# A change to a kernel

A Trainium2 kernel in raw Bass. Each change is traced through the code before it is run; then its result is given, and at the end why.

## The inputs

From the reference program:

~~~python
D_MODEL = 2048
BATCH = 1
SEQ = 256
DEPTH = 1
DEC_BATCH = 8
DEC_SEQ = 8
PAST_LEN = 2048
PAGE_SIZE = 128
HEAD_DIM = 64
ATTN_WIDTH = D_MODEL // 2
N_HEADS_A = ATTN_WIDTH // HEAD_DIM
N_KV_HEADS = 4
GQA = N_HEADS_A // N_KV_HEADS
KV_WIDTH = N_KV_HEADS * HEAD_DIM
CMP_BLOCK = 32
CMP_STRIDE = 16
SEL_BLOCK = 64
SEL_TOPK = 16
WINDOW = 512
SEL_Q_BLOCK = 32
WIN_Q_BLOCK = 128
NUM_BUCKETS = 32
MAX_DISTANCE = 128
SSM_WIDTH = D_MODEL // 4
SSM_GROUP = 16
SSM_GROUPS = SSM_WIDTH // SSM_GROUP
SSM_STATE = 64
GMLP_WIDTH = D_MODEL // 4
GMLP_GROUPS = 4
GMLP_GROUP_DIM = GMLP_WIDTH // GMLP_GROUPS
CHUNK = 128
MIX_WIDTH = ATTN_WIDTH + SSM_WIDTH + GMLP_WIDTH
IN_SPLITS = (ATTN_WIDTH, 6 * KV_WIDTH, 3 * N_HEADS_A, SSM_WIDTH, GMLP_WIDTH, GMLP_WIDTH)
IN_WIDTH = ATTN_WIDTH + 6 * KV_WIDTH + 3 * N_HEADS_A + SSM_WIDTH + 2 * GMLP_WIDTH
MOE_GROUPS = 4
EXPERTS_PER_GROUP = 4
N_EXPERTS = MOE_GROUPS * EXPERTS_PER_GROUP
INNER_TOP_K = 2
D_EXPERT = D_MODEL // 4
EPS = 1e-6
~~~

The reference program's inputs, by name, type and shape:

~~~text
x_prompt: float32 [1, 256, 2048]
x_sample: float32 [8, 8, 2048]
cache_kv_cmp: float32 [160, 1, 128, 4, 2, 64]
cache_kv_sel: float32 [160, 1, 128, 4, 2, 64]
cache_kv_win: float32 [8, 1, 512, 4, 2, 64]
state_ssm_re: float32 [8, 1, 32, 64]
state_ssm_im: float32 [8, 1, 32, 64]
page_table: int32 [8, 16]
rel_bias: float32 [32, 16]
norm_mix: float32 [1, 2048]
w_in: float32 [1, 2048, 4144]
qk_norm: float32 [1, 4, 64]
cmp_pos: float32 [1, 2, 32, 64]
cmp_w1: float32 [1, 2, 2048, 64]
cmp_w2: float32 [1, 2, 64, 64]
ssm_a_re: float32 [1, 32, 64]
ssm_a_im: float32 [1, 32, 64]
ssm_log_dt: float32 [1, 32]
ssm_b_re: float32 [1, 32, 64, 16]
ssm_b_im: float32 [1, 32, 64, 16]
ssm_c_re: float32 [1, 32, 16, 64]
ssm_c_im: float32 [1, 32, 16, 64]
ssm_d: float32 [1, 512]
ssm_glu_w: float32 [1, 512, 512]
ssm_glu_b: float32 [1, 512]
gmlp_norm: float32 [1, 512]
gmlp_ws: float32 [1, 4, 128, 128]
gmlp_bs: float32 [1, 4, 128]
out_norm: float32 [1, 2048]
w_out: float32 [1, 2048, 2048]
norm_ffn: float32 [1, 2048]
router_group_w: float32 [1, 2048, 4]
router_group_b: float32 [1, 4]
router_expert_w: float32 [1, 4, 2048, 4]
router_expert_b: float32 [1, 4, 4]
expert_w1: float32 [1, 16, 2048, 512]
expert_w3: float32 [1, 16, 2048, 512]
expert_w2: float32 [1, 16, 512, 2048]
~~~

## The kernel

This version passes the check below. Parts that the changes do not touch are left out, as marked.

~~~python
from contextlib import ExitStack
import numpy as np
import concourse.bass as bass
from concourse import mybir
F32 = mybir.dt.float32
F32R = mybir.dt.float32r
I32 = mybir.dt.int32
ALU = mybir.AluOpType
ACT = mybir.ActivationFunctionType
AX_X = mybir.AxisListType.X
P = 128
D = 2048
KT = D // P
SEQ, NB, NS = 256, 8, 8
NTS = NB * NS
T = SEQ + NTS
# ... lines 17 to 21 left out
HD, NQ, NKV, G = 64, 16, 4, 4
# ... lines 23 to 29 left out
O_Q, O_KV, O_GATE, O_U, O_UG, O_VG = 0, 1024, 2560, 2608, 3120, 3632
# ... lines 31 to 43 left out
def constants():
# ... lines 45 to 79 left out
    at, off = {}, 0
    for k, a in c.items():
        pack[:a.shape[0], off:off + a.shape[1]] = a
        at[k] = (off, a.shape[0], a.shape[1])
# ... lines 84 to 93 left out
def view(ap, *dims):
    return bass.AP(ap.tensor, ap.offset, [list(ap.ap[0])] + [list(d) for d in dims])
def dram(ap, offset, *dims):
    return bass.AP(ap.tensor, offset, [list(d) for d in dims])
class Chain:
    def __init__(self, eng, sem, base=0):
        self.eng, self.sem, self.base, self.n = eng, sem, base, 0
# ... lines 101 to 104 left out
    def wait(self, n=None):
        self.eng.wait_ge(self.sem, self.base + (self.n if n is None else n))
    def link(self, ins):
        self.mark(ins)
        self.wait()
# ... lines 110 to 141 left out
def phase_norm_in(nc, m, io):
    with ExitStack() as ctx:
# ... lines 144 to 148 left out
        rms = ctx.enter_context(nc.sbuf_tensor("norm_rms", [P, 3], F32))
        rstd = ctx.enter_context(nc.sbuf_tensor("norm_rstd", [P, 3], F32))
        tps = ctx.enter_context(nc.psum_tensor("norm_tps", [P, 4, 512], F32))
# ... lines 152 to 183 left out
        def _(dve):
# ... lines 185 to 187 left out
            dve.tensor_copy(m.feat[:], tps[:, 0, :NFEAT]).then_inc(feat_ready, 1)
            dve.wait_ge(bias_done, 1)
            dve.tensor_copy(brow[:, :512], tps[:NQ, 3, :]).then_inc(brow_ready, 1)
            dve.tensor_copy(brow[:, 512:], tps[:NQ, 0, P:P + LB - 512]).then_inc(brow_ready, 1)
# ... lines 192 to 213 left out
        def _(pe):
# ... lines 215 to 221 left out
            pe.matmul(tps[:NQ, 0, P:P + LB - 512], m.tab[:], C("bias_onehot")[:, 512:], start=True, stop=True).then_inc(bias_done, 1)
# ... lines 223 to 273 left out
    def chunk(i, c, last=False):
# ... lines 275 to 287 left out
def stream_act(act, z, copy_out):
# ... lines 289 to 292 left out
    act.sem_inc(z.used, 4)
# ... lines 294 to 299 left out
def phase_project(nc, m, io):
    with ExitStack() as ctx:
# ... lines 302 to 309 left out
        def _(sp):
            sp.dma_start(io["bias_rep"], dram(io["bias_rows"], D0 - 2 * P + 1, (0, P), (LB, NQ), (1, TRI))).then_inc(m.rep_out, 16)
# ... lines 312 to 321 left out
        def _(dve):
            def copy_out(i, c):
# ... lines 324 to 328 left out
                dve.tensor_tensor(m.proj[:NTS, 2, bass.ds((2 * i + c) * PCH, PCH)], acc[c][2][:NTS, :PCH], second[c][:], ALU.add).then_inc(free_v, 1)
            dve.sem_inc(free_v, 2)
            stream_dve(dve, z, copy_out)
        @block.scalar
        def _(act):
# ... lines 334 to 336 left out
            act.sem_inc(free_a, 2)
# ... lines 338 to 376 left out
def phase_compress(nc, m, io):
    kv_flat = NKV * 2 * HD
    with ExitStack() as ctx:
# ... lines 380 to 386 left out
        tps, zps, kps, vps = psm("cmp_tps", [P, 4, 512]), psm("cmp_zps", [P, 2, 512]), psm("cmp_kps", [P, 512]), psm("cmp_vps", [P, 512])
        n_ = lambda n: m.sem("cmp_" + n)
# ... lines 389 to 392 left out
        squared, sum_made, rooted, k_step = n_("squared"), n_("sum_made"), n_("rooted"), n_("k_step")
# ... lines 394 to 399 left out
        def _(sp):
            for t in range(2):
                sp.dma_start(dram(io["p_kv_cmp"], t * P * kv_flat, (kv_flat, P), (1, kv_flat)),
                             m.proj[:, t, O_KV:O_KV + kv_flat]).then_inc(m.p_cmp_out, 16)
            m.store(sp, dram(io["s_kv_cmp"], 0, (kv_flat, NTS), (1, kv_flat)), m.proj[:NTS, 2, O_KV:O_KV + kv_flat])
# ... lines 405 to 420 left out
        def _(pe):
# ... lines 422 to 425 left out
            def turn(q, kv):
                for g in range(q.tiles):
                    out = bank(q.first[kv] + g)
                    for c in range(4):
                        h, j = divmod(4 * g + c, q.tiles)
                        pair = q.pages[:, j, (h * 2 + kv) * P:(h * 2 + kv + 1) * P]
                        mm = pe.transpose(out[:, c * P:(c + 1) * P], pair, m.const("by_pair"))
                    mm.then_inc(turned, 1)
            def turn_heads(q, t):
                r = ROWS[t]
                pe.wait_ge(pairs_ready, t + 1)
                for g in range(4):
                    out = bank(q.heads + g)
                    for c in range(3):
                        mm = pe.transpose(out[:, c * P:c * P + r], view(hw[:r, 2 * (3 * g + c), :], (1, P)), m.const("ident")[:r, :r])
# ... lines 441 to 464 left out
            def key_sums(s, q):
                pe.wait_ge(squared, s + 1)
                pe.matmul(kps[:, :2 * q.blocks], m.const("half_ones"), ksq[:, :2 * q.blocks], start=True, stop=True).then_inc(sum_made, 1)
            pe.wait_ge(m.cmp_w_in, 16 * 7)
            for kv in range(2):
                for n in range(16):
                    col = FEAT_AT["cmp_pos"][0] + kv * 16 + n
                    half = (n // 8) ^ kv
                    mm = pe.matmul(kps[kv * HD:kv * HD + HD, 0:1], m.w1[:, kv, n % 8, half * HD:half * HD + HD],
                                   m.feat[:, col:col + 1], start=(n == 0), stop=(n == 15))
# ... lines 475 to 507 left out
        def _(dve):
# ... lines 509 to 530 left out
            def head_squares(t):
                r = ROWS[t]
                q = m.proj[:r, t, O_Q:O_Q + AW]
                k = view(m.proj[:r, t, O_KV + kv_flat:O_KV + kv_flat + 1], (kv_flat, 2), (2 * HD, NKV), (1, HD))
                v.mark(dve.tensor_tensor(view(hw[:r, 0, :], (1, AW)), q, q, ALU.mult))
                v.link(dve.tensor_tensor(view(hw[:r, NQ, :], (NKV * HD, 2), (HD, NKV), (1, HD)), k, k, ALU.mult))
                dve.tensor_reduce(ssq[:r, t, :], hw[:r], AX_X, ALU.add).then_inc(head_sum, 1)
                dve.wait_ge(head_sum, t + 1)
            def head_pairs(t):
                r = ROWS[t]
                q = view(m.proj[:r, t, O_Q:], (HD, NQ), (1, HD))
                k = view(m.proj[:r, t, O_KV + kv_flat:O_KV + kv_flat + 1], (kv_flat, 2), (2 * HD, NKV), (1, HD))
# ... lines 543 to 545 left out
                v.mark(dve.tensor_tensor(q, q, view(rstd[:r, t, :], (1, NQ), (0, HD)), ALU.mult))
                v.link(dve.tensor_tensor(k, k, view(rstd[:r, t, NQ:], (NKV, 2), (1, NKV), (0, HD)), ALU.mult))
                if t:
                    dve.wait_ge(turned, seqs[HEADS_IN[t - 1]].heads + 4)
                for p in range(2):
                    v.mark(dve.tensor_tensor(view(hw[:r, 8 * p, :], (HD, 2), (2 * HD, G), (1, HD)),
                                             view(m.proj[:r, t, O_Q + p * 512:], (G * HD, 2), (HD, G), (1, HD)),
                                             view(m.qkg[:r, 0, :], (0, 2), (0, G), (1, HD)), ALU.mult))
                v.link(dve.tensor_tensor(view(hw[:r, NQ, :], (KVW, 2), (HD, NKV), (1, HD)), k, gain_k, ALU.mult))
                v.link(dve.tensor_tensor(k, k, gain_k, ALU.mult))
                dve.sem_inc(pairs_ready, 1)
# ... lines 557 to 580 left out
        def _(act):
# ... lines 582 to 594 left out
            def root(s, q):
                n = 2 * q.blocks
                act.wait_ge(sum_made, s + 1)
# ... lines 598 to 605 left out
            for s, q in enumerate(seqs):
# ... lines 607 to 621 left out
                if s == 6:
                    for t in range(3):
                        r = ROWS[2 - t]
                        g = m.proj[:r, 2 - t, O_GATE:O_GATE + 48]
# ... lines 626 to 629 left out
def load_sample_rows(eng, m, io, half, b, kv, wrows, wsem, rows, sem, turned=None, free=None):
# ... lines 631 to 641 left out
def phase_prompt_attention(nc, m, io):
    steps = [(t, h) for t in range(2) for h in range(NKV)]
    kv_flat = NKV * 2 * HD
    with ExitStack() as ctx:
# ... lines 646 to 652 left out
        osw, oc = sb("pa_osw", [P, 2, G * HD]), sb("pa_oc", [P, G * HD])
        S = ctx.enter_context(nc.psum_tensor("pa_S", [P, 4, 512], F32))
        X = ctx.enter_context(nc.psum_tensor("pa_X", [P, 512], F32))
        tps = ctx.enter_context(nc.psum_tensor("pa_tps", [P, 2, 512], F32))
        O = ctx.enter_context(nc.psum_tensor("pa_O", [P, 512], F32))
        bias_tri = sb("pa_bias", [P, NQ, 2 * P])
        near = sb("bias_new_keys", [P, NS])
        A, bt, t1 = sb("s5_small", [P, 16, ST]), sb("s5_b_part", [P, 2, ST, SC]), sb("s5_power_part", [P, 2, ST, CH // 2])
        qz = sb("pa_q_padded", [P, NQ, 2 * P])
        n_ = lambda n: m.sem("pa_" + n)
# ... lines 663 to 675 left out
        def _(sp):
            sp.wait_ge(m.rep_out, 16)
            sp.dma_start(bias_tri[:], dram(io["bias_rep"], P - 1, (NQ * TRI - 1, P), (TRI, NQ), (1, 2 * P))).then_inc(tri_in, 16)
            sp.dma_start(io["gate_rows"], m.proj[:NTS, 2, O_GATE:O_GATE + 48]).then_inc(gate_out, 16)
            for i in range(NS):
                to = slice(i, P, NS)
                sp.dma_start(m.bias_win[to, :], dram(io["bias_rows"], NS - 1 - i, (LB, NQ), (1, WIN))).then_inc(bias_in, 16)
                sp.dma_start(near[to, :], dram(io["bias_rows"], D0 - i, (LB, NQ), (1, NS))).then_inc(bias_in, 16)
                sp.dma_start(m.bias_cmp[to, NC_S - 7:], dram(io["bias_rows"], D0 - 97 - i, (LB, NQ), (16, 7))).then_inc(bias_in, 16)
            sp.wait_ge(gate_out, 16)
            for i in range(NS):
                for br in range(3):
                    sp.dma_start(m.gate_s[i:P:NS, br, :],
                                 dram(io["gate_rows"], i * 48 + br * NQ, (1, NQ), (48 * NS, NB))).then_inc(gate_in, 16)
            load_late_inputs(sp, m, io)
            for t in range(3):
                r = ROWS[t]
                if t < 2:
                    for out, br in ((io["p_kv_sel"], 1), (io["p_kv_win"], 2)):
                        o = O_KV + br * kv_flat
                        m.store(sp, dram(out, t * P * kv_flat, (kv_flat, P), (1, kv_flat)), m.proj[:, t, o:o + kv_flat])
                else:
                    o = O_KV + kv_flat
                    m.store(sp, dram(io["s_kv_sel"], 0, (kv_flat, NTS), (1, kv_flat)), m.proj[:NTS, 2, o:o + kv_flat])
                    for b in range(NB):
                        m.store(sp, dram(io["s_kv_win"], (b * WIN + WIN - NS) * kv_flat, (kv_flat, NS), (1, kv_flat)),
                                m.proj[b * NS:b * NS + NS, 2, o + kv_flat:o + 2 * kv_flat])
            m.store(sp, dram(io["s_kv_win"], 0, (WIN * kv_flat, NB), (1, (WIN - NS) * kv_flat)),
                    dram(io["cache_kv_win"], NS * kv_flat, (WIN * kv_flat, NB), (1, (WIN - NS) * kv_flat)))
            k_in, v_in, wk_in, wv_in = m.row_in
            load_sample_rows(sp, m, io, 0, 0, 0, m.wkrows, wk_in, m.krows, k_in)
            sp.wait_ge(gate_in, 16 * 3 * NS)
        @block.tensor
        def _(pe):
# ... lines 710 to 728 left out
            for i, (t, h) in enumerate(steps):
# ... lines 730 to 733 left out
                for j, (br, kt) in enumerate(groups(t)):
# ... lines 735 to 737 left out
                    for g in range(G):
                        if br:
                            mm = pe.transpose(tps[:, n % 2, g * P:(g + 1) * P], lg[i % 2][:, br - 1, g, kt * P:(kt + 1) * P], m.const("ident"))
                        else:
                            mm = pe.transpose(tps[:nc_, n % 2, g * P:(g + 1) * P], lc[i][:, g, :nc_], m.const("ident"))
# ... lines 743 to 748 left out
                for g in range(G):
                    pe.matmul(X[:, 256 + g * HD:256 + (g + 1) * HD], pTc[:nc_, g * P:(g + 1) * P],
                              m.vc_p[:nc_, h * HD:(h + 1) * HD], start=True, stop=True)
                    for br in (1, 2):
                        for kt in range(t + 1):
                            v = O_KV + br * kv_flat + h * 2 * HD + HD
                            mm = pe.matmul(O[:, (br - 1) * 256 + g * HD:(br - 1) * 256 + (g + 1) * HD],
                                           pT[:, (br - 1) * 2 + kt, g * P:(g + 1) * P], m.proj[:, kt, v:v + HD],
# ... lines 757 to 759 left out
        def _(dve):
# ... lines 761 to 776 left out
            def logits_and_maxima(i):
# ... lines 778 to 786 left out
                dve.sem_inc(logits_read, 1)
# ... lines 788 to 794 left out
            for i, (t, h) in enumerate(steps):
# ... lines 796 to 800 left out
                gates = view(m.proj[:, t, O_GATE + h * G:], (NQ, 3), (1, G))
# ... lines 802 to 804 left out
                o = m.proj[:, t, O_Q + h * G * HD:O_Q + (h + 1) * G * HD]
                v.mark(dve.tensor_tensor(view(osw[:, 0, :], (HD, 2 * G), (1, HD)), view(O[:], (HD, 2 * G), (1, HD)), view(fac[:, 4:], (1, 2 * G), (0, HD)), ALU.mult))
                v.link(dve.tensor_tensor(view(oc[:], (HD, G), (1, HD)), view(X[:, 256:], (HD, G), (1, HD)), view(fac[:], (1, G), (0, HD)), ALU.mult))
                v.link(dve.tensor_tensor(oc[:], oc[:], osw[:, 0, :], ALU.add))
                dve.tensor_tensor(o, oc[:], osw[:, 1, :], ALU.add).then_inc(o_read, 1)
# ... lines 810 to 816 left out
            dve.wait_ge(bias_in, 16 * 3 * NS)
            dve.tensor_copy(m.bias_cmp[:, :NC_S - 7], view(m.bias_win[:, 100:101], (0, NC_S - 7)))
            dve.tensor_tensor(view(m.bias_new[:, 0, :], (NS, NB * NB), (1, NS)), view(m.const("own_seq"), (NS, NB * NB), (1, NS)),
                              view(near[:], (0, NB * NB), (1, NS)), ALU.add)
# ... lines 821 to 858 left out
class Turned:
    def __init__(self, order, turned0, v0, a0):
        self.at, self.order = {}, order
        self.v0, self.a0 = v0, a0
        done = {"v": v0, "a": a0}
        for i, (name, eng) in enumerate(order):
            done[eng] = done[eng] + 1
            self.at[name] = (i, eng, turned0 + (i + 1), done[eng])
    def bank(self, name):
        return self.at[name][0] % 2
    def turned(self, name):
        return self.at[name][2]
    def wait_stored(self, pe, sems, name):
        i, eng, _, n = self.at[name]
        pe.wait_ge(sems[eng], n)
    def wait_bank(self, pe, sems, name):
        i = self.at[name][0]
# ... lines 876 to 888 left out
def phase_sample_attention(nc, m, io):
    kv_flat = NKV * 2 * HD
    NK = PAST + NTS
    with ExitStack() as ctx:
# ... lines 893 to 902 left out
        osum, oc = sb("sa_out", [P, HD]), sb("sa_cmp_out", [P, HD])
        psm = lambda n, sh: ctx.enter_context(nc.psum_tensor(n, sh, F32))
        tps, S, X, O = psm("sa_tps", [P, 2, 512]), psm("sa_S", [P, 4, 512]), psm("sa_X", [P, 512]), psm("sa_O", [P, 512])
        n_ = lambda n: m.sem("sa_" + n)
        k_in, v_in, wk_in, wv_in = m.row_in
        pages_used, wrows_used = n_("pages_used"), n_("wrows_used")
        q_ready, x_ready, turned, stored_v, stored_a = n_("q_ready"), n_("x_ready"), n_("turned"), n_("stored_v"), n_("stored_a")
        win_ready, early_read, neg_c, neg_w, neg_s = n_("win_ready"), n_("early_read"), n_("neg_c"), n_("neg_w"), n_("neg_s")
# ... lines 911 to 917 stand in the diff
        STEP = len(SA_NOW + SA_NEXT + SA_LAST + SA_CMP)
        KEYS_AT = len(SA_NOW + SA_NEXT)
        def load_keys(eng, half, b, free=None):
            load_sample_rows(eng, m, io, half, b, 0, wkrows, wk_in, krows, k_in, turned, free)
        def load_values(eng, half, b):
            load_sample_rows(eng, m, io, half, b, 1, wvrows, wv_in, vrows, v_in)
# ... lines 924 to 929 left out
                load_values(eng, half, b)
            eng.wait_ge(pages_used, NB - 1)
            load_values(eng, half, NB - 1)
        @block.gpsimd
        def _(pool):
            load_all(pool, 1)
# ... lines 936 to 945 stand in the diff
            def turn(g, name, tiles):
                g.wait_bank(pe, stored, name)
                for c, (src, w) in enumerate(tiles):
                    mm = pe.transpose(tps[:w, g.bank(name), c * P:(c + 1) * P], src, I)
                mm.then_inc(turned, 1)
            def arrived(b, sems, n):
# ... lines 952 to 973 left out
            def compressed(b):
                pe.matmul(X[:, 128:128 + NBLK], pTc[:], m.const("overlap"), start=True, stop=True).then_inc(u_ready, 1)
# ... lines 976 to 978 left out
                pe.matmul(X[:, 192:192 + NBLK], m.const("sum_group"), U[:], start=True, stop=True).then_inc(score_ready, 1)
            def step(b, more, before):
# ... lines 981 to 992 left out
                new_v = lambda br: view(m.proj[:NTS, 2, O_KV + br * kv_flat + HD:], (2 * HD, NKV), (1, HD))
# ... lines 994 to 996 left out
                if more:
                    turn_keys(b + 1, g)
                    pe.wait_ge(sel_read, b + 1)
# ... lines 1000 to 1002 left out
                pe.wait_ge(o_done, b + 1)
# ... lines 1004 to 1018 left out
                pe.matmul(O[:, :KVW], pT[:NTS, NPG * P:], new_v(1), start=False, stop=True).then_inc(o_ready, 1)
# ... lines 1020 to 1036 left out
        def copy_turned(eng, copy, g, name):
            _, e, n, _ = g.at[name]
# ... lines 1039 to 1064 left out
        def _(dve):
            def set_q(b):
                for hh in range(2):
                    r0 = hh * HD
                    dve.tensor_copy(view(qb[r0:r0 + HD, 0, hh * 32:], (64, 2), (NS, G), (1, NS)),
                                         view(m.qkT[r0:r0 + HD, 0, bass.ds(b * NS + 2 * P, NS)], (G * T, 2), (T, G), (1, NS)))
# ... lines 1071 to 1093 left out
            def compressed_output(b):
                dve.wait_ge(oc_ready, b + 1)
                for h in range(NKV):
                    r = slice(h * 32, h * 32 + 32)
                    cp = dve.tensor_scalar(oc[r, :], S[r, 1, h * HD:(h + 1) * HD], gb[r, 0:1], None, ALU.mult)
                cp.then_inc(oc_read, 1)
            def step(b, more):
# ... lines 1101 to 1106 left out
                dve.tensor_tensor(sc[:], X[:, 192:192 + NBLK], m.const("sel_keep"), ALU.mult).then_inc(score_read, 1)
                dve.wait_ge(score_read, b + 1)
                v.link(dve.tensor_tensor(sc[:], sc[:], m.const("sel_force"), ALU.add))
# ... lines 1110 to 1126 left out
                dve.scalar_tensor_tensor(out=Ls[:, PAST:], in0=X[:, 320:320 + NTS], scalar=SCALE,
                                         in1=m.bias_new[:, bass.ds(b, 1), :].rearrange("p a b -> p (a b)"), op0=ALU.mult, op1=ALU.add).then_inc(sel_read, 1)
                v.wait()
                dve.wait_ge(sel_read, b + 1)
# ... lines 1131 to 1144 left out
                dve.wait_ge(o_ready, b + 1)
                dve.wait_ge(oc_read, b + 1)
                dve.wait_ge(o_out, b * 16 + 16)
                for part, col, before in ((2, 1, oc), (1, 2, osum)):
                    for h in range(NKV):
# ... lines 1150 to 1152 left out
                        if part == 1 and h == NKV - 1:
                            ins.then_inc(o_done, 1)
# ... lines 1155 to 1158 left out
                dve.wait_ge(o_done, b + 2)
# ... lines 1160 to 1162 left out
            dve.sem_inc(o_done, 1)
# ... lines 1164 to 1180 left out
        def _(act):
# ... lines 1182 to 1186 left out
            def store_o(b):
                act.wait_ge(o_done, b + 2)
                act.dma_start(io["o_rows"][bass.ds(b, 1)].rearrange("b p d -> p (b d)"), osum[:]).then_inc(o_out, 16)
# ... lines 1190 to 1198 left out
            act.sem_inc(o_out, 16)
# ... lines 1200 to 1208 left out
ST = SG * SN // P
CH = 16
# ... lines 1211 to 1227 left out
def state_arguments(dve, v, m, A, dt_exp, v_arg):
    AR, AI = m.feat[:, FEAT_AT["ssm_a_re"][0]:][:, :ST], m.feat[:, FEAT_AT["ssm_a_im"][0]:][:, :ST]
    ldt, tt, ts = m.s5_ldt, dve.tensor_tensor, dve.tensor_scalar
# ... lines 1231 to 1237 left out
    v.link(dve.scalar_tensor_tensor(out=A[:, 6, :], in0=A[:, 7, :], scalar=-TWO_PI_HI, in1=A[:, 6, :], op0=ALU.mult, op1=ALU.add))
    v.link(dve.scalar_tensor_tensor(out=A[:, 6, :], in0=A[:, 7, :], scalar=-TWO_PI_LO, in1=A[:, 6, :], op0=ALU.mult, op1=ALU.add))
    v.link(ts(A[:, 2, :], A[:, 6, :], 3.1415925, -3.1415925, ALU.min, ALU.max))
    v.link(dve.scalar_tensor_tensor(out=A[:, 7, :], in0=A[:, 2, :], scalar=-1.0, in1=A[:, 2, :], op0=ALU.mult, op1=ALU.min))
# ... lines 1242 to 1246 left out
def state_inputs(dve, v, m, A, bt, dt_exp, sin_made):
    AR, AI = m.feat[:, FEAT_AT["ssm_a_re"][0]:][:, :ST], m.feat[:, FEAT_AT["ssm_a_im"][0]:][:, :ST]
    a2, ai2, braw, tt, ts = m.s5_a, m.s5_ai, m.s5_b, dve.tensor_tensor, dve.tensor_scalar
# ... lines 1250 to 1271 left out
def state_powers(dve, v, m, A, t1):
    a2, ai2, pw, jump, jump_i = m.s5_a, m.s5_ai, m.s5_pw, m.s5_jump, m.s5_jump_i
    tt, ts = dve.tensor_tensor, dve.tensor_scalar
# ... lines 1275 to 1289 left out
    last = [view(pw[:, ri, 0, CH - 1:], (CH, ST)) for ri in range(2)]
    for k in range(4):
        v.mark(dve.tensor_copy(jump[:, k, 0, :], last[0]))
        v.mark(dve.tensor_copy(jump[:, k, 1, :], last[0]))
        v.mark(dve.tensor_copy(jump_i[:, k, 0, :], last[1]))
        v.mark(ts(jump_i[:, k, 1, :], last[1], -1.0, None, ALU.mult))
        if k < 3:
            new, tmp = A[:, 14, :], A[:, 15, :]
            nxt = [A[:, 4 + 2 * (k % 2), :], A[:, 5 + 2 * (k % 2), :]]
            v.mark(tt(new, last[0], last[0], ALU.mult))
            v.mark(tt(tmp, last[1], last[1], ALU.mult))
            v.link(tt(nxt[1], last[0], last[1], ALU.mult))
            v.mark(tt(nxt[0], new, tmp, ALU.subtract))
            v.link(ts(nxt[1], nxt[1], 2.0, None, ALU.mult))
            last = nxt
# ... lines 1305 to 1316 left out
def phase_s5(nc, m, io):
    with ExitStack() as ctx:
# ... lines 1319 to 1323 left out
        uT, H = sb("s5_uT", [P, 4, T]), sb("s5_H", [P, 2, ST, T])
        h0 = sb("s5_h0", [P, 2, NB, ST])
        a2, ai2, pw, jump, jump_i = m.s5_a, m.s5_ai, m.s5_pw, m.s5_jump, m.s5_jump_i
        parts = sb("s5_parts", [P, 2, 4, 4, CH * (CH - 1)])
        t1, t2 = (view(parts[:, 1, 2 * x, 0, 0:1], (ST * CH, 2), (CH, ST), (1, CH)) for x in range(2))
# ... lines 1329 to 1331 left out
        y, yg, sg = sb("s5_y", [P, 4, T]), sb("s5_yg", [P, 4, T]), sb("s5_sig", [P, 4, T])
        tps = ctx.enter_context(nc.psum_tensor("s5_tps", [P, 4, 512], F32))
        yps = ctx.enter_context(nc.psum_tensor("s5_yps", [P, 4, 512], F32))
        n_ = lambda n: m.sem("s5_" + n)
        v_step = n_("v_step")
        bx_ready, cx_ready, ct_turned, ct_stored, turned, stored, x_made, x_stored = n_("bx_ready"), n_("cx_ready"), n_("ct_turned"), n_("ct_stored"), n_("turned"), n_("stored"), n_("x_made"), (n_("x_stored_v"), n_("x_stored_a"))
        init, pool_step, s_done, recurred, parts_made = n_("sample_ready"), n_("pool_step"), n_("sample_done"), n_("recurred"), n_("parts_made")
        y_made, y_ready, gelu, z_made, sig, sq_ready = n_("y_made"), n_("y_ready"), n_("gelu"), n_("z_made"), n_("sig"), n_("sq_ready")
        n_ready, n_high = n_("norm_ready"), n_("norm_high")
        sum_made, rms, ends_ready, ends_turned, ends_stored = n_("sum_made"), n_("rms"), n_("ends_ready"), n_("ends_turned"), n_("ends_stored")
        block = ctx.enter_context(nc.Block())
# ... lines 1343 to 1348 stand in the diff
            m.store(sp, dram(io["p_ssm_re"], 0, (P, ST), (1, P)), endrow[:ST, 2, :])
            m.store(sp, dram(io["p_ssm_im"], 0, (P, ST), (1, P)), endrow[ST:2 * ST, 2, :])
        N_IN = 16 * 9
        @block.tensor
        def _(pe):
            pe.wait_ge(in_done, N_IN)
            I = m.const("ident")
            n = 0
            for t in range(3):
                if n >= 4:
                    pe.wait_ge(stored, n - 3)
                for k in range(4):
                    mm = pe.transpose(tps[:, n % 4, k * P:k * P + ROWS[t]], m.proj[:ROWS[t], t, O_U + k * P:O_U + (k + 1) * P], I[:ROWS[t], :ROWS[t]])
# ... lines 1362 to 1372 left out
            for j in range(2 * ST):
# ... lines 1374 to 1377 left out
                pe.matmul(x_bank(j)[:, :T], BT[r, ri, i // 4, :], uT[r, i // 4, :], start=True, stop=True).then_inc(x_made, 1)
# ... lines 1379 to 1388 left out
            for q in range(4):
                for ri in range(2):
                    for r0 in range(0, P, 32):
                        pe.matmul(yps[r0:r0 + 32, q, :T], CT[:, ri, q, r0:r0 + 32], H[:, ri, 4 * q + r0 // 32, :], start=(ri == 0), stop=False)
# ... lines 1393 to 1396 left out
            for q in range(4):
                pe.wait_ge(parts_made, 4 * (q + 1))
                for x in range(4):
                    for r0 in range(0, P, 32):
                        mm = pe.matmul(view(yps[r0:r0 + 32, q, 1:], (CH, CH), (1, CH - 1)), CT[:, x // 2, q, r0:r0 + 32],
                                       view(parts[:, q % 2, x, r0 // 32, :], (CH - 1, CH), (1, CH - 1)), start=False, stop=(x == 3))
                mm.then_inc(y_made, 1)
            pe.wait_ge(y_ready, 4)
            pe.wait_ge(gelu, 4)
            for mo in range(4):
                for k in range(4):
# ... lines 1408 to 1417 stand in the diff
                ri, i = divmod(j, ST)
                act.wait_ge(x_made, j + 1)
                act.copy(H[:, ri, i, :], x_bank(j)[:, :T]).then_inc(x_stored[1], 1)
            for ri in range(2):
                act.wait_ge(ct_turned, ri + 1)
                act.copy(view(CT[:, ri, 0, :], (1, 512)), yps[:, ri, :]).then_inc(ct_stored, 1)
            for k in range(4):
                act.wait_ge(y_ready, k + 1)
                act.activation(yg[:, k, :], y[:, k, :], ACT.Gelu_apprx_tanh).then_inc(gelu, 1)
            gb = FEAT_AT["ssm_glu_b"][0]
            for mo in range(4):
                act.wait_ge(z_made, mo + 1)
                act.activation(sg[:, mo, :], yps[:, mo, :T], ACT.Sigmoid, bias=m.feat[:, gb + mo:gb + mo + 1]).then_inc(sig, 1)
            act.wait_ge(sum_made, 1)
            act.activation(sg[:, 0, :], tps[:, 3, :T], ACT.Sqrt, bias=m.eps[:], scale=1.0 / 512).then_inc(rms, 1)
            for mo in range(4):
                act.wait_ge(n_ready, mo + 1)
                split_high(act.copy, m.ssmTh[:, mo, :T], y[:, mo, :]).then_inc(n_high, 1)
# ... lines 1436 to 1444 left out
        def at_p(j):
            return view(H[:, 0, 0, j * CH:], (ST * T, 2), (T, ST), (1, CH))
        def at_s(j):
            return view(H[:, 0, 0, 2 * P + j * NB:], (ST * T, 2), (T, ST), (1, NB))
        def carried_parts(dve, q):
# ... lines 1450 to 1452 left out
            for x, (p, c) in enumerate(((0, 0), (1, 1), (0, 2), (1, 0))):
                out = view(parts[:, q % 2, x, 0, :], (CH * (CH - 1), 4), (CH - 1, CH), (1, CH - 1))
                dve.tensor_tensor(out, power[p], start[c], ALU.mult).then_inc(parts_made, 1)
        @block.gpsimd
        def _(pool):
            c = Chain(pool, pool_step)
            pool.wait_ge(in_done, N_IN)
            for ri in range(2):
                for par in range(2):
                    last = pool.tensor_scalar(cx[:, ri, :, par, :], craw[:, ri], m.const("even_group")[:, par:par + 1], (1.0, -1.0)[ri], ALU.mult, ALU.mult)
            last.then_inc(cx_ready, 1)
            pool.wait_ge(init, 1)
            for j in range(1, NS):
                recur(pool, c, at_s(j), at_s(j - 1), NB, q1[:], q2[:], a2[:, 0, :], ai2[:, 0, :])
            c.link(pool.tensor_copy(ends[:], view(H[:, 0, 0, 2 * P + (NS - 1) * NB:], (ST * T, 2), (1, NB), (T, ST))))
            pool.sem_inc(s_done, 1)
        @block.vector
        def _(dve):
            v = Chain(dve, v_step)
            tt, ts = dve.tensor_tensor, dve.tensor_scalar
            for ri in range(2):
                for par in range(2):
                    last = ts(bx[:, ri, :, par, :], bb[:, ri], m.const("low_half")[:, par:par + 1], None, ALU.mult)
            last.then_inc(bx_ready, 1)
            for n in range(6):
                dve.wait_ge(turned, n + 1)
                if n < 2:
                    c = dve.tensor_copy(view(uT[:, 0, n * 8:], (T, 4), (CH, CH), (1, 8)), view(tps[:, n, :], (P, 4), (1, CH), (CH, 8)))
                elif n == 2:
                    c = dve.tensor_copy(view(uT[:, 0, 2 * P:], (T, 4), (NB, NS), (1, NB)), view(tps[:, n, :], (P, 4), (1, NS), (NS, NB)))
# ... lines 1483 to 1487 left out
            for j in range(0, 2 * ST, 2):
                ri, i = divmod(j, ST)
                dve.wait_ge(x_made, j + 1)
                dve.tensor_copy(H[:, ri, i, :], x_bank(j)[:, :T]).then_inc(x_stored[0], 1)
# ... lines 1492 to 1497 left out
            for ri in range(2):
                c = view(H[:, ri, 0, 2 * P:], (T, ST), (1, NB))
                v.mark(tt(c, c, q2[:, 1 - ri], ALU.add))
            v.wait()
            dve.sem_inc(init, 1)
            for j in range(1, CH):
                recur(dve, v, at_p(j), at_p(j - 1), CH, t1, t2, a2[:, 0, :], ai2[:, 0, :])
            dve.sem_inc(recurred, 1)
            v.link(dve.tensor_copy(carry[:], at_p(CH - 1)))
            for k in range(4):
                s_, n = 1 << k, CH - (1 << k)
                c = lambda at, count: view(carry[:, 0, 0, at:], (ST * CH, 2), (CH, ST), (1, count))
# ... lines 1510 to 1513 left out
            dve.sem_inc(ends_ready, 1)
            dcol = FEAT_AT["ssm_d"][0]
            def add_input(k):
                dve.wait_ge(y_made, k + 1)
                dve.scalar_tensor_tensor(out=y[:, k, :], in0=uT[:, k, :], scalar=m.feat[:, dcol + k:dcol + k + 1], in1=yps[:, k, :T],
                                         op0=ALU.mult, op1=ALU.add).then_inc(y_ready, 1)
            for q in range(4):
                carried_parts(dve, q)
                if q:
                    add_input(q - 1)
                else:
                    for n in range(3):
                        dve.wait_ge(ends_turned, n + 1)
                        r = 2 * ST if n == 2 else P
# ... lines 1528 to 1538 stand in the diff
            in_time = ((0, (1, CH), (CH, CH)), (2 * P, (1, NB), (NB, NS)))
# ... lines 1540 to 1546 stand in the diff
                dve.wait_ge(n_high, mo + 1)
                for t in range(3):
                    x = slice(t * P, t * P + ROWS[t])
                    split_low(dve, low_part(m.ssmTl, m.ssmTh, t, mo), y[:, mo, x], m.ssmTh[:, mo, x])
def phase_gmlp(nc, m, io):
    with ExitStack() as ctx:
# ... lines 1553 to 1557 left out
        tps = ctx.enter_context(nc.psum_tensor("gm_tps", [P, 512], F32))
        sps = ctx.enter_context(nc.psum_tensor("gm_sps", [NTS, 64], F32))
        mps = ctx.enter_context(nc.psum_tensor("gm_mix", [P, 3, 512], F32))
        n_ = lambda n: m.sem("gm_" + n)
# ... lines 1562 to 1566 left out
        def _(sp):
            sp.wait_ge(vn, 3)
            m.store(sp, dram(io["p_gmlp_v"], 0, (512, P), (1, 512)), m.proj[:, 1, O_VG:O_VG + 512])
            m.store(sp, dram(io["s_gmlp_v"], 0, (512, NTS), (1, 512)), m.proj[:NTS, 2, O_VG:O_VG + 512])
        @block.scalar
        def _(act):
            for t in range(3):
                g = m.proj[:ROWS[t], t, O_UG:O_UG + 1024]
# ... lines 1575 to 1580 left out
        def _(pe):
            pe.wait_ge(in_done, 32)
            for g in range(4):
                mm = pe.transpose(tps[:, g * P:(g + 1) * P], ws[:, g, :], m.const("ident"))
            mm.then_inc(turned, 1)
            pe.wait_ge(wT_ready, 1)
            pe.matmul(sps[:, :32], m.const("spread8"), view(wT[:NS, 0, :], (P, 4), (1, NS)), start=True, stop=True)
            pe.matmul(sps[:, 32:36], m.const("spread8"), m.feat[:NS, bs:bs + 4], start=True, stop=True).then_inc(spread, 1)
            pe.wait_ge(wS_ready, 1)
            for t in range(3):
                pe.wait_ge(vn, t + 1)
                for g in range(4):
                    v = m.proj[:ROWS[t], t, O_VG + g * P:O_VG + (g + 1) * P]
# ... lines 1594 to 1596 left out
        def _(dve):
            v = Chain(dve, v_step)
            dve.wait_ge(turned, 1)
            dve.tensor_tensor(wT[:], view(tps[:], (P, 4), (1, P)), view(m.const("causal_T"), (0, 4), (1, P)), ALU.mult).then_inc(wT_ready, 1)
            dve.wait_ge(spread, 1)
            v.link(dve.tensor_copy(bsS[:], sps[:, 32:36]))
            dve.tensor_tensor(view(wS[:, 0, :], (NTS, 4), (NS, NB), (1, NS)), view(sps[:], (NS, 4), (0, NB), (1, NS)),
                              view(m.const("causal_seq_T"), (0, 4), (NS, NB), (1, NS)), ALU.mult).then_inc(wS_ready, 1)
            for t in range(3):
                r = ROWS[t]
                x = m.proj[:r, t, O_VG:O_VG + 512]
# ... lines 1608 to 1611 left out
            for t in range(3):
                r = ROWS[t]
                x = view(m.proj[:r, t, O_VG:], (P, 4), (1, P))
# ... lines 1615 to 1618 left out
            for t in range(3):
                r = ROWS[t]
                dve.wait_ge(mixed, t + 1)
                for g in range(4):
                    u = m.proj[:r, t, O_UG + g * P:O_UG + (g + 1) * P]
                    b_ = m.feat[:, bs + g:bs + g + 1] if t < 2 else bsS[:, g:g + 1]
                    v.mark(dve.scalar_tensor_tensor(out=u, in0=mps[:r, t, g * P:(g + 1) * P], scalar=b_, in1=u, op0=ALU.add, op1=ALU.mult))
def turn_with_gain_pe(pe, m, src, tps, jobs, ready, turned, stored):
    for n, (t, k0) in enumerate(jobs):
# ... lines 1628 to 1631 left out
        for j in range(4):
            mm = pe.transpose(tps[:, n % 2, j * P:j * P + r], src(t, k0 + j), m.const("ident")[:r, :r])
        mm.then_inc(turned, 1)
def phase_merge(nc, m, io):
    with ExitStack() as ctx:
        sb = lambda n, sh: ctx.enter_context(nc.sbuf_tensor(n, sh, F32))
        junk, ssq, rms, rstd = sb("mg_junk", [P, 1024]), sb("mg_ssq", [P, 6]), sb("mg_rms", [P, 6]), sb("mg_rstd", [P, 6])
        tps = ctx.enter_context(nc.psum_tensor("mg_tps", [P, 2, 512], F32))
        n_ = lambda n: m.sem("mg_" + n)
# ... lines 1641 to 1645 left out
        def part(t, c):
            r = ROWS[t]
            return m.proj[:r, t, O_Q:O_Q + AW] if c == 0 else m.proj[:r, t, O_UG:O_UG + 512]
# ... lines 1649 to 1654 left out
        def _(act):
            for t in range(3):
                r = ROWS[t]
                if t == 2:
                    act.wait_ge(m.o_back, 16 * NB)
# ... lines 1660 to 1668 left out
        def _(pe):
            src = lambda t, k: m.proj[:ROWS[t], t, O_Q + k * P:O_Q + (k + 1) * P] if k < 8 else \
                m.proj[:ROWS[t], t, O_UG + (k - 8) * P:O_UG + (k - 7) * P]
            turn_with_gain_pe(pe, m, src, tps, jobs, lambda e, n: e.wait_ge(normed, 2 * (n // 3) + n % 3 // 2 + 1), turned, stored)
        @block.vector
        def _(dve):
# ... lines 1675 to 1681 left out
            split_turned_dve(dve, jobs, lambda n: tps[:, n % 2, :], tmp,
                             lambda k0: m.feat[:, FEAT_AT["out_norm"][0] + (k0 if k0 < 8 else 12):][:, :4],
# ... lines 1684 to 1710 left out
def phase_out(nc, m, io):
    NCH = D // 512
    with ExitStack() as ctx:
# ... lines 1714 to 1717 left out
        n_ = lambda n: m.sem("out_" + n)
# ... lines 1719 to 1746 left out
        def _(dve):
# ... lines 1748 to 1759 left out
            dve.sem_inc(free_v, 2)
# ... lines 1761 to 1769 left out
        def _(act):
# ... lines 1771 to 1774 left out
            act.sem_inc(free_a, 2)
# ... lines 1776 to 1782 left out
def phase_route(nc, m, io):
    with ExitStack() as ctx:
        sb = lambda n, sh: ctx.enter_context(nc.sbuf_tensor(n, sh, F32))
        h2T, rw, rb = sb("rt_h2T", [P, KT, T]), m.rt_w, m.rt_b
# ... lines 1787 to 1795 left out
        tps = ctx.enter_context(nc.psum_tensor("rt_tps", [P, 2, 512], F32))
        lps = ctx.enter_context(nc.psum_tensor("rt_lps", [P, 3, 512], F32))
        pps = ctx.enter_context(nc.psum_tensor("rt_pps", [P, 64], F32))
        n_ = lambda n: m.sem("rt_" + n)
# ... lines 1800 to 1808 left out
        def _(pe):
# ... lines 1810 to 1818 left out
            for t in range(3):
                for t2 in range(t + 1):
                    pe.matmul(pps[:, 4 * t:4 * t + 4], m.const("before" if t2 == t else "ones"), oh[:, t2, :], start=(t2 == 0), stop=(t2 == t))
            for t in range(3):
                mm = pe.matmul(pps[:, 12:16], m.const("ones"), oh[:, t, :], start=(t == 0), stop=(t == 2))
# ... lines 1824 to 1833 left out
        def _(dve):
# ... lines 1835 to 1850 left out
            def rank(x, n, out):
# ... lines 1852 to 1856 left out
                v.link(tt(b_, b_, view(m.const("earlier4"), (0, n), (4, 4), (1, 4)), ALU.mult))
# ... lines 1858 to 1861 left out
            ts(oh[:, 2, :], oh[:, 2, :], m.const("low_half")[:, 0:1], None, ALU.mult).then_inc(oh_ready, 1)
# ... lines 1863 to 1892 left out
            v.link(tt(wst[:], view(m.const("iota"), (1, ITEMS), (0, 4)), view(start[:], (0, ITEMS), (1, 4)), ALU.subtract))
# ... lines 1894 to 1898 left out
            v.link(tt(wst[:], actv[:], view(m.const("group4"), (0, ITEMS), (1, 4)), ALU.mult))
# ... lines 1900 to 1923 left out
def phase_moe(nc, m, io):
    with ExitStack() as ctx:
# ... lines 1926 to 1933 left out
        X = m.proj[:, 0, D:2 * D]
# ... lines 1935 to 1937 left out
        n_ = lambda n: m.sem("ex_" + n)
        landed, w_high, w_low = m.ex_landed, m.ex_high, m.ex_low
        free, D_ready, D_turned, DT_ready, g_made, g_ready = n_("slot_free"), n_("D_ready"), n_("D_turned"), n_("DT_ready"), n_("g_made"), n_("g_ready")
        x_made, x_high, x_low, silu, gated = n_("x_made"), n_("x_high"), n_("x_low"), n_("silu"), n_("gated")
# ... lines 1942 to 1954 left out
        def _(pool):
# ... lines 1956 to 1958 left out
            pool.sem_inc(paused, 1)
# ... lines 1960 to 1971 left out
        def _(sp):
            sp.sem_inc(w_low, RING)
# ... lines 1974 to 1988 left out
        def _(pe):
            I = m.const("ident")
            def token_ids():
                for t in range(3):
                    mm = pe.matmul(B[:, 1, 508:509], Dm[:ROWS[t], t, :], m.const("token_id")[:ROWS[t], t:t + 1], start=(t == 0), stop=(t == 2))
# ... lines 1994 to 2013 left out
            with pe.Fori(0, count(pe)) as w:
# ... lines 2015 to 2018 left out
                for q, (mat, e) in enumerate(order):
# ... lines 2020 to 2023 left out
                    elif mat != "w2" and e > 0:
                        pe.wait_ge(silu if mat == "w1" else gated, w * NE + e)
                    for c in range(4):
# ... lines 2027 to 2045 left out
                        if n in turn_at:
                            f_ = turn_at.index(n)
                            pe.wait_ge(gated, w * NE + (f_ + 1))
# ... lines 2049 to 2056 left out
                        if n in gather_at:
# ... lines 2058 to 2061 left out
                            if q_ == 1:
                                pe.wait_ge(gated, w * NE + NE)
# ... lines 2064 to 2085 left out
        def _(act):
            act.sem_inc(free, RING)
# ... lines 2088 to 2096 left out
            with act.Fori(0, count(act)) as w:
                for n in range(CHUNKS):
# ... lines 2099 to 2101 left out
                    if mat == "w1" and n % 4 == 3:
                        act.wait_ge(free, used("w1", e, w))
                        if e:
                            act.wait_ge(gated, w * NE + e)
# ... lines 2106 to 2117 left out
        def _(dve):
# ... lines 2119 to 2121 left out
            def places(w):
                dve.tensor_copy(sl[:], view(m.slot[:, 0, bass.ds(w, 1)], (SLOTS, 3))).then_inc(slot_ready, 1)
                dve.wait_ge(slot_ready, w + 1)
                for t in range(3):
                    d = dve.tensor_scalar(Dm[:, t, :], m.const("iota"), sl[:, t:t + 1], None, ALU.is_equal)
# ... lines 2127 to 2138 left out
            dve.sem_inc(y_low, 4)
# ... lines 2140 to 2142 left out
            with dve.Fori(0, count(dve)) as w:
                dve.wait_ge(g_made, w + 1)
                dve.tensor_copy(gsl[:], B[:, 1, :NE]).then_inc(g_ready, 1)
                for n in range(CHUNKS):
# ... lines 2147 to 2153 left out
                    if n == PLACES_AT:
                        dve.wait_ge(D_turned, w + 1)
                        dve.tensor_copy(view(DT[:, 0, :], (1, T)).bitcast(F32R), B[:, 0, :T]).then_inc(DT_ready, 1)
# ... lines 2157 to 2159 left out
                    if mat == "w3" and n % 4 == 3:
                        dve.wait_ge(silu, w * NE + (e + 1))
                        dve.wait_ge(free, used("w3", e, w))
                        dve.scalar_tensor_tensor(out=hid[:], in0=A[:, 1, :], scalar=gsl[:, e:e + 1], in1=s1[:], op0=ALU.mult, op1=ALU.mult).then_inc(gated, 1)
# ... lines 2164 to 2178 left out
def memory(nc, ctx):
    m = Memory()
    m.pack, at = constants()
    m.sem = nc.alloc_semaphore
    sb = lambda name, shape: ctx.enter_context(nc.sbuf_tensor(name, shape, F32))
    m.cpack = sb("cpack", list(m.pack.shape))
    def const(name):
        off, rows, cols = at[name]
        return m.cpack[:rows, off:off + cols]
    m.const = const
    free = at["bias_onehot"][0]
    m.rt_w, m.rt_b = view(m.cpack[:, free:], (20, KT), (1, 20)), m.cpack[:, free + 20 * KT:free + 20 * KT + 20]
    m.feat = sb("feat", [P, NFEAT])
    m.eps = sb("eps", [P, 1])
    m.tab = sb("rel_table", [33, NQ])
# ... lines 2194 to 2200 left out
    def store(eng, dst, src, then=None):
        m.n_out += 16
        eng.dma_start(dst, src).then_inc(m.out_done, 16)
    m.SA_V = 32
    m.store = store
    m.w_in_landed = [m.sem(f"w_in_landed{s}") for s in range(4)]
# ... lines 2207 to 2212 stand in the diff
        m.phase_sems.append(nc.alloc_semaphore(name))
        return m.phase_sems[-1]
    m.sem = phase_sem
    return m
def recycle_semaphores(nc, m, io):
    nums = [s.num for s in m.phase_sems]
# ... lines 2219 to 2228 left out
def decoder_step(nc, io):
    with ExitStack() as ctx:
# ... lines 2231 to 2234 left out
        m.proj = sb(ctx, "proj", [P, 3, IN_W])
# ... lines 2236 to 2247 left out
        with ExitStack() as s:
# ... lines 2249 to 2251 left out
            m.qkT = sb(s, "qkT", [P, 12, T])
# ... lines 2253 to 2266 left out
        with ExitStack() as s:
# ... lines 2268 to 2275 left out
            m.x1, m.h2 = m.proj[:, :, 0:D], m.proj[:, :, D:2 * D]
# ... lines 2277 to 2280 left out
OUTS = (("y_prompt", (1, SEQ, D)), ("y_sample", (NB, NS, D)),
        ("p_kv_cmp", (1, 1, SEQ) + KV_TAIL), ("p_kv_sel", (1, 1, SEQ) + KV_TAIL), ("p_kv_win", (1, 1, SEQ) + KV_TAIL),
        ("p_ssm_re", (1, 1, SG, SN)), ("p_ssm_im", (1, 1, SG, SN)), ("p_gmlp_v", (1, 1, P, 512)),
        ("s_kv_cmp", (NB, 1, NS) + KV_TAIL), ("s_kv_sel", (NB, 1, NS) + KV_TAIL), ("s_kv_win", (NB, 1, WIN) + KV_TAIL),
        ("s_ssm_re", (NB, 1, SG, SN)), ("s_ssm_im", (NB, 1, SG, SN)), ("s_gmlp_v", (NB, 1, NS, 512)))
def kernel(**inputs):
# ... lines 2287 to 2291 left out
    io = {}
# ... lines 2293 to 2295 left out
        io[name] = nc.dram_tensor(name, shape, F32, kind="ExternalOutput").ap()
    io["bias_rows"] = nc.dram_tensor("bias_rows", (NQ, LB), F32).ap()
    io["bias_rep"] = nc.dram_tensor("bias_rep", (P, NQ, TRI), F32).ap()
    io["gate_rows"] = nc.dram_tensor("gate_rows", (NTS, 3 * NQ), F32).ap()
    io["h2_rows"] = nc.dram_tensor("h2_rows", (T, D), F32).ap()
    io["o_rows"] = nc.dram_tensor("o_rows", (NB, P, HD), F32).ap()
# ... lines 2302 to 2304 left out
~~~

## The check

Each version is built for the chip and then run in the instruction-level simulator with its race detector on. The run must end, and the outputs must be finite and agree with the reference within bounds. A version can fail by a data race, a semaphore race, a deadlock, NaN or inf, wrong values, a read of memory that it has not written, or a refusal by the build. The simulator fills memory that was never written with NaN and refuses most reads of bytes that still belong to an earlier tile. The race detector takes semaphore waits and drains, with what follows from them, as order. Queue order serves between TensorE's matmuls and transposes, except in the row-tile case below; on another engine it does not order a compute instruction's write after an earlier compute instruction's read, whatever the distance. It also counts as data races, when nothing orders them, two engines on one PSUM bank and 32-partition quadrant, reads included; two matmuls from different row tiles of one tiling mode into one bank and quadrant; and two Pool instructions in which different Q7 cores both read or both write the same 16 partitions, the cores being counted from each operand's start partition. A wait on an engine's compute instruction covers its earlier compute instructions. Most reads of SBUF or PSUM bytes last written under another tensor's name are refused, padding included.

## Change 1, to the kernel above

~~~diff
--- before.py
+++ after.py
@@ -911,7 +911,7 @@
         exp_c, exp_w, exp_s, pc_ready = n_("exp_c"), n_("exp_w"), n_("exp_s"), n_("pc_ready")
         u_ready, u_stored, score_ready, score_read = n_("u_ready"), n_("u_stored"), n_("score_ready"), n_("score_read")
         oc_ready, oc_read, sel_ready, sel_read, o_ready, o_done, o_out = (n_("oc_ready"), n_("oc_read"), n_("sel_ready"),
-                                                                         n_("sel_read"), n_("o_ready"), n_("o_done"), n_("o_out"))
+                                                                         n_("sel_read"), n_("o_ready"), n_("o_done"), m.o_out)
         zeroed, v_step = n_("zeroed"), n_("v_step")
         block = ctx.enter_context(nc.Block())
         stored = {"v": stored_v, "a": stored_a}
@@ -936,10 +936,6 @@
         @block.sync
         def _(sp):
             load_all(sp, 0)
-            sp.wait_ge(o_out, 16 * NB + 16)
-            for b in range(NB):
-                sp.dma_start(view(m.proj[b * NS:b * NS + NS, 2, O_Q:], (HD, NQ), (1, HD)),
-                             dram(io["o_rows"], b * P * HD, (HD, NS), (NS * HD, NQ), (1, HD))).then_inc(m.o_back, 16)
         @block.tensor
         def _(pe):
             I = m.const("ident")
@@ -1343,6 +1339,10 @@
         x_bank = lambda j: (tps, yps)[j // 4 % 2][:, j % 4, :]
         @block.sync
         def _(sp):
+            sp.wait_ge(m.o_out, 16 * NB + 16)
+            for b in range(NB):
+                sp.dma_start(view(m.proj[b * NS:b * NS + NS, 2, O_Q:], (HD, NQ), (1, HD)),
+                             dram(io["o_rows"], b * P * HD, (HD, NS), (NS * HD, NQ), (1, HD))).then_inc(m.o_back, 16)
             sp.wait_ge(ends_stored, 3)
             m.store(sp, dram(io["s_ssm_re"], 0, (P, P), (1, P)), endrow[:, 0, :])
             m.store(sp, dram(io["s_ssm_im"], 0, (P, P), (1, P)), endrow[:, 1, :])
@@ -1408,10 +1408,8 @@
                     mm = pe.matmul(yps[:, mo, :T], glu[:, k, mo * P:(mo + 1) * P], yg[:, k, :], start=(k == 0), stop=(k == 3))
                 mm.then_inc(z_made, 1)
             pe.wait_ge(ends_stored, 3)
-            pe.wait_ge(sq_ready, 4)
-            for mo in range(4):
-                mm = pe.matmul(tps[:, 3, :T], m.const("ones"), y[:, mo, :], start=(mo == 0), stop=(mo == 3))
-            mm.then_inc(sum_made, 1)
+            pe.wait_ge(sq_ready, 1)
+            pe.matmul(tps[:, 3, :T], m.const("ones"), y[:, 0, :], start=True, stop=True).then_inc(sum_made, 1)
         @block.scalar
         def _(act):
             for j in range(1, 2 * ST, 2):
@@ -1528,11 +1526,14 @@
                         dve.tensor_copy(endrow[:r, n, :], tps[:r, n, :P]).then_inc(ends_stored, 1)
             add_input(3)
             dve.wait_ge(gelu, 4)
+            gated = view(parts[:, 0, 0, 0, 0:1], (T, 4), (1, T))
             for mo in range(4):
-                if mo == 0:
-                    dve.wait_ge(sig, 4)
-                v.link(tt(yg[:, mo, :], yg[:, mo, :], sg[:, mo, :], ALU.mult))
-                tt(y[:, mo, :], yg[:, mo, :], yg[:, mo, :], ALU.mult).then_inc(sq_ready, 1)
+                dve.wait_ge(sig, mo + 1)
+                v.link(tt(gated[:, mo, :], yg[:, mo, :], sg[:, mo, :], ALU.mult))
+                v.link(tt(y[:, mo, :], gated[:, mo, :], gated[:, mo, :], ALU.mult))
+                if mo:
+                    v.link(tt(y[:, 0, :], y[:, 0, :], y[:, mo, :], ALU.add))
+            dve.sem_inc(sq_ready, 1)
             dve.wait_ge(rms, 1)
             v.link(dve.reciprocal(sg[:, 1, :], sg[:, 0, :]))
             oc = FEAT_AT["out_norm"][0] + 8
@@ -1540,7 +1541,7 @@
             for mo in range(4):
                 for at, outer, inner in in_time:
                     out = view(y[:, mo, at:], (inner[1], outer[1]), (1, inner[1]))
-                    last = dve.scalar_tensor_tensor(out=out, in0=view(yg[:, mo, at:], outer, inner), scalar=m.feat[:, oc + mo:oc + mo + 1],
+                    last = dve.scalar_tensor_tensor(out=out, in0=view(gated[:, mo, at:], outer, inner), scalar=m.feat[:, oc + mo:oc + mo + 1],
                                                     in1=view(sg[:, 1, at:], outer, inner), op0=ALU.mult, op1=ALU.mult)
                 last.then_inc(n_ready, 1)
             for mo in range(4):
@@ -2207,6 +2208,7 @@
     m.w_out_landed = [m.sem(f"w_out_landed{s}") for s in range(4)]
     m.pool_in = [m.sem(f"pool_{x}_in") for x in ("sel_k", "sel_v", "win_k", "win_v")]
     m.pool_pages_in = [m.sem(f"pool_cmp_pages_in{u}") for u in range(2)]
+    m.o_out = m.sem("sa_o_out")
     m.o_back, m.s5_in, m.gm_in, m.h2_out = m.sem("o_back"), m.sem("s5_in"), m.sem("gm_in"), m.sem("h2_rows_out")
     m.phase_sems = []
     def phase_sem(name):
~~~

### Trace

**Step 1. The hunks.**
- Sample attention: `o_out` becomes `m.o_out` instead of the phase semaphore `sa_o_out`.
- Sample attention, sync: removes the wait for `16 * NB + 16 = 144` and eight DMAs from `io["o_rows"]` into `m.proj[..., 2, O_Q:]`.
- S5, sync: gains the same wait and DMAs, ahead of `ends_stored`.
- S5, tensor: four accumulating matmuls into `tps[:, 3, :T]` become one over `y[:, 0, :]`; `sq_ready` goes from 4 to 1.
- S5, vector: products go to `gated`, a view of `parts` slot 0; `sig` is waited per `mo`; squares are summed into `y[:, 0, :]`.
- S5, vector: the scale step reads `gated` instead of `yg`.
- `memory`: allocates `m.o_out` before `m.phase_sems = []`.

**Step 2. Does the semaphore survive into S5 with the right value?** `m.o_out = m.sem("sa_o_out")` runs while `m.sem` is still `nc.alloc_semaphore`, so it is not in `m.phase_sems`, the list that `recycle_semaphores` reads. The increments are `act.sem_inc(o_out, 16)` and eight DMA completions of 16: 16 + 128 = 144. The S5 wait is reachable, and nothing in S5 must run before those stores. The total semaphore count cannot be formed from the printed lines. One name moved scope.

**Step 3. Does `gated` fit, and is slot 0 free?** T = 256 + 64 = 320, so `gated` takes 4 * 320 = 1280 elements. Slot 0 of `parts` has 4 * 4 * 240 = 3840. `t1` and `t2` start at `parts[:, 1, ...]`, which is the other slot.

Slot 0 is written for q = 0 and q = 2 and read by the matmuls of those trips. `add_input(3)` waits `y_made` 4, set by PE's q = 3 group; that covers PE's earlier reads at q = 2. PE had waited `parts_made`, so the old DVE writes are ordered as well. `gated[:, mo, :]` is written before it is read, under the name `s5_parts`. The overlay is sound.

**Step 4. Was the single `sig` 4 wait needed?** Before, `yg` was overwritten while PE's GLU matmuls for later `mo` read every `yg[:, k, :]`. Now `yg` is only read. At mo = 0, `sig` 1 gives `sg[:, 0, :]`; at mo = 3, `sig` 4 gives the last. `y` is overwritten only after `dve.wait_ge(gelu, 4)`, so ScalarE has finished with it. DVE does not touch `yps` in this loop, so there is no bank conflict with the GLU matmuls or sigmoids.

**Step 5. The sum.** mo = 0 writes g0² to `y[:, 0]`. mo = 1 writes g1² to `y[:, 1]`, then adds it; mo = 3 ends with all four squares. Each op is a `v.link`, which increments and waits, so the Trainium skill's VectorE warning that program order does not make a same-engine read after write safe is met. There are 4 + 4 + 3 = 11 links.

`dve.sem_inc(sq_ready, 1)` is a sequencer instruction, but the last `v.link` has already waited. PE waits 1, and the all-ones matmul sums 128 partitions, giving the same 512-term sum. `start=True, stop=True` suits one matmul. Bank 3 of `tps` was last read by ScalarE and VectorE before `gelu` 4 and `y_ready` 4, which PE waited for.

**Step 6. Reuse of `sg` and `y` afterwards.** ScalarE's `Sqrt` into `sg[:, 0, :]` waits `sum_made`, which follows all DVE reads of `sg`. DVE rewrites `y` only after `rms`, which follows the PE read of `y[:, 0]`. `gated` keeps the four products until the scale step. Ordered throughout.

**Step 7. The moved DMAs' destination.** They write `m.proj` rows b * 8 to b * 8 + 7, tile 2, from `O_Q`, width 1024. S5's printed reads of `m.proj` start at `O_U` = 2608 and gMLP's at `O_UG` = 3120. Merge waits `act.wait_ge(m.o_back, 16 * NB)` before tile 2. No clash there.

**Step 8. What else went with the removed wait?** The source of each store is `osum`, declared by `osum, oc = sb("sa_out", [P, HD]), ...` inside the sample phase. `store_o(b)` issues a DMA that reads it and adds 16 to `o_out`.

In the vector step, `dve.wait_ge(o_out, b * 16 + 16)` gives 16 for b = 0, 64 for b = 3 and 128 for b = 7. Value 128 covers the initial 16 and stores 0 to 6. Store 7, which brings 144, was waited on inside the phase only by the removed `sp.wait_ge(o_out, 16 * NB + 16)`, on the printed lines.

Is there another guard? `store_o` itself waits only `o_done`, which concerns `osum` being filled, not read. The end of a Block may bring engines together, but a DMA is finished only when its semaphore reaches the full count; the Trainium skill's DMA page makes that semaphore the ordering an author has. So store 7 can still be reading `osum` when the phase's tensors are freed.

**Step 9. Who takes those bytes next?** In S5 only sync waits 144. Pool starts on `in_done` and writes `cx`; DVE writes `bx`, `uT`, `H` and `parts`; ScalarE waits on PE results. None of their printed waits derives from `m.o_out` or `m.o_back`.

S5's locals are big: `uT` 5120 bytes, `H` 2 * 16 * 320 * 4 = 40960, `h0` 1024, `parts` 30720, and `y`, `yg`, `sg` 15360, which is 93184 bytes per partition before the unseen ones. `osum` is 256 bytes in the space the sample phase gave back. Its exact address is in left-out lines, so overlap is not proved, but little of the free region would escape S5. A write there is unordered with the DMA's read: a write after a read across engines.

**Step 10. Weighing.** The arithmetic, the overlay on `parts`, and the semaphore's new scope all hold. The fault that remains is the lost end-of-phase wait, which also protected `osum` until its last store had read it. If S5's allocation covers that spot, as its size suggests, the race detector would be expected to report the S5 write against store 7's read before any wrong value is compared. The reservation is placement and what the end of a Block orders.

Verdict before the run: it fails with a data race (chance of passing: 36 in 100).

### Result

The version failed with a data race.

~~~text
RaceCondition: Single-core race (core 0)
WRITE(s5_parts) without proper synchronization with prior op READ(sa_out) that updates sa_o_out to 144, but this WRITE only waited on sa_o_out >= 128. The prior op is SDMA packets on HWDGE queue of Activation (qActDynamicHW) engines 0,1,2,3,4,5,6,7,8,9,10,11,12,13,14,15 (#7 on engine 0).
Prior Instruction I-8701 : ACT DMACopy wait:S[sa_o_done]>=9 out=[dt.float32@o_rows_set+57344:[[64, 128], [1, 64]]] in=[dt.float32@sa_out_set:[[64, 128], [1, 64]]] queue=qActDynamicHW mode=Copy oob_is_err=True cce_op=AluOpType.bypass single_packet=False ant_dge_precooked=True  update:S[sa_o_out]+=16
Current Instruction I-9337 : DVE TensorTensor out=[dt.float32@s5_parts_set+6720:[[7680, 128], [1, 960]]] in=[dt.float32@s5_powers_set+320:[[512, 128], [1, 64], [0, 15]], dt.float32@s5_carry_set+64:[[512, 128], [16, 4], [0, 16], [1, 15]]] op=AluOpType.mult  update:S[s5_parts_made]++1
~~~

## Trying a fix

Steps 8 and 9 found it. The prior read of `sa_out` is store 7, bringing `sa_o_out` to 144; DVE's write covers `s5_parts` elements 6720 to 7679 (q odd, x = 3), knowing only 128. The wait removed from the sample phase must return; the DMAs stay in S5.

~~~diff
--- before.py
+++ after.py
@@ -937,4 +937,5 @@
         def _(sp):
             load_all(sp, 0)
+            sp.wait_ge(o_out, 16 * NB + 16)
         @block.tensor
         def _(pe):
~~~

Sync again sees 144 before the sample phase ends, so every S5 tensor placed over `osum` should follow its last read, through the same end-of-Block order the passing kernel likely used. The count is unchanged at 16 + 128, no semaphore or space is added, and S5's own wait is already met. The remaining risk is a fault the abort hid, in the `gated` overlay or the new sum; steps 3 to 6 order both, so passing is likely. Chance of passing: 91 in 100.

The patched version passed the check.

The run confirms that waiting for 144 inside the sample phase orders the S5 writes; the patched version was not run on a chip. It cures the fault. It gives up the overlap of the last store with S5's start and makes S5's own wait redundant. "must return" is too strong: a wait for 144 on DVE before its first S5 write would also order the reported pair. The end-of-Block order was guessed.

## Why change 1 failed

The deciding rule is on the Trainium skill's DMA page: only the full semaphore count shows that a DMA has finished. In the passing kernel the sync engine's wait stood inside the sample block, where it held for the last store's read of `osum` as well as for the read back; the block's end likely passed that order on. The hazard is real on a chip, though how often the short store would still be reading is not known.

The trace in hindsight. Step 8 decided it: the phase's remaining waits covered stores 0 to 6, and the full count had no waiter left there. Step 9 left the overlap unproved for want of the printed addresses; the message settles it. The doubt about the end of a Block is settled too for this store: it did not wait for ScalarE's unfinished DMA, and the patched version passes once an engine has done so before it.

Step 4 is false where it says "Before, `yg` was overwritten while PE's GLU matmuls for later `mo` read"; before, `dve.wait_ge(sig, 4)` put the overwrite after all of them.

To carry over. When a wait on a DMA's completion moves to a later phase, list the source buffer that DMA reads as well as the data it delivers, and check that each engine reusing those bytes still follows the full count.
